# A change to a kernel

A Trainium2 kernel in Tile for eight cores. Each change is traced through the code before it is run; then its result is given, and at the end why.

## The inputs

From the reference program:

~~~python
D_MODEL = 1024
BATCH = 1
SEQ = 1024
DEPTH = 1
CHUNK = 64
N_MEM = 256
N_MIXERS = 3
MIXER_W = D_MODEL
GDN_DK = 128
GDN_DV = 128
GDN_HEADS = MIXER_W // GDN_DV
GDN_KW = GDN_HEADS * GDN_DK
GDN_VW = GDN_HEADS * GDN_DV
GDN_QKV = 2 * GDN_KW + GDN_VW
CONV_K = 4
ML_DQK = 64
ML_DV = 128
ML_HEADS = MIXER_W // ML_DV
ML_KW = ML_HEADS * ML_DQK
ML_VW = ML_HEADS * ML_DV
SB_DH = 64
SB_HEADS = MIXER_W // SB_DH
SB_W = SB_HEADS * SB_DH
SB_BLOCK = 128
MEM_HEADS = 4
MEM_DH = 128
MEM_W = MEM_HEADS * MEM_DH
MIX_W = MIXER_W + MEM_W
GDN_IN = GDN_QKV + GDN_VW + 2 * GDN_HEADS + MEM_W
ML_IN = 2 * ML_KW + 2 * ML_VW + 2 * ML_HEADS + MEM_W
SB_IN = 3 * SB_W + MEM_W
D_FF = -(-8 * D_MODEL // (3 * 256)) * 256
N_GDN = (DEPTH + 2) // N_MIXERS
N_ML = (DEPTH + 1) // N_MIXERS
N_SB = DEPTH // N_MIXERS
EPS = 1e-6
kernel_name = "hybrid_gdn_mlstm_stickbreak_mem_trunk"
_drawn_inputs = setup_float32
def setup_float32(seed: int = 0) -> dict:
    key = jax.random.key(0)
    ks = jax.random.split(key, 24)
    dt = jnp.exp(jax.random.uniform(ks[14], (N_GDN, GDN_HEADS), jnp.float32,
                                    minval=math.log(1e-3), maxval=math.log(1e-1)))
    return {
        "x": jax.random.normal(ks[0], (BATCH, SEQ, D_MODEL), jnp.float32),
        "mem": jax.random.normal(ks[1], (BATCH, N_MEM, D_MODEL), jnp.float32),
        "mem_norm": _gain(ks[2], (D_MODEL,)),
        "norm_pre_mix": _gain(ks[3], (DEPTH, D_MODEL)),
        "norm_post_mix": _gain(ks[4], (DEPTH, D_MODEL)),
        "norm_pre_ffn": _gain(ks[5], (DEPTH, D_MODEL)),
        "norm_post_ffn": _gain(ks[6], (DEPTH, D_MODEL)),
        "w_mem_kv": _w(ks[7], (DEPTH, D_MODEL, 2 * MEM_W), D_MODEL),
        "w_out": _w(ks[8], (DEPTH, MIX_W, D_MODEL), MIX_W),
        "w_ffn_in": _w(ks[9], (DEPTH, D_MODEL, 2 * D_FF), D_MODEL),
        "w_ffn_out": _w(ks[10], (DEPTH, D_FF, D_MODEL), D_FF),
        "gdn_w_in": _w(ks[11], (N_GDN, D_MODEL, GDN_IN), D_MODEL),
        "gdn_conv": _w(ks[12], (N_GDN, CONV_K, GDN_QKV), CONV_K),
        "gdn_a_log": jnp.log(jax.random.uniform(ks[13], (N_GDN, GDN_HEADS), jnp.float32, minval=1.0, maxval=16.0)),
        "gdn_dt_bias": dt + jnp.log(-jnp.expm1(-dt)),
        "gdn_out_norm": _gain(ks[15], (N_GDN, GDN_DV)),
        "ml_w_in": _w(ks[16], (N_ML, D_MODEL, ML_IN), D_MODEL),
        "ml_i_bias": 0.1 * jax.random.normal(ks[17], (N_ML, ML_HEADS), jnp.float32),
        "ml_f_bias": jax.random.uniform(ks[18], (N_ML, ML_HEADS), jnp.float32, minval=3.0, maxval=6.0),
        "ml_out_norm": _gain(ks[19], (N_ML, ML_DV)),
        "sb_w_in": _w(ks[20], (N_SB, D_MODEL, SB_IN), D_MODEL),
    }
def setup_float32(seed=0):
    import zlib
    import numpy as np
    out = dict(_drawn_inputs(seed))
    spreads = {}
    factors = {'mem_norm': 8.0,
     'norm_post_mix': 3.5,
     'norm_pre_ffn': 3.261,
     'norm_post_ffn': 16.415,
     'gdn_out_norm': 20.37}
    for name, (base, spread) in spreads.items():
        noise = np.random.default_rng([zlib.crc32(name.encode()), seed]).standard_normal(out[name].shape)
        drawn = base * np.exp(spread * noise) if base else spread * noise
        out[name] = __import__('jax').numpy.asarray(drawn.astype(out[name].dtype))
    for name, factor in factors.items():
        out[name] = (out[name] * factor).astype(out[name].dtype)
    return out
def setup_inputs():
    return {k: jnp.asarray(v).astype(jnp.bfloat16) for k, v in setup_float32(0).items()}
~~~

## The kernel

This version passes the check below. Parts that the changes do not touch are left out, as marked.

~~~python
from contextlib import ExitStack
import ml_dtypes
import numpy as np
import concourse.bass as bass
from concourse import mybir
from concourse.replica_groups import get_cc_xor_peer_info
BF = mybir.dt.bfloat16
F32 = mybir.dt.float32
AF = mybir.ActivationFunctionType
ALU = mybir.AluOpType
AX = mybir.AxisListType
EPS = 1e-6
GROUPS = [list(range(8))]
LEVELS = (2, 4, 8, 16, 32, 64)
R8 = ("core_a", "core_b", "hbm")
WF_KEEP = 2
def input_shard_spec():
    return {"x": (None, R8, None), "w_mem_kv": (None, None, R8)}
def _constants():
    i = np.arange(128)
    m, c = i[:, None], i[None, :]
    blocks = [
# ... lines 23 to 35 left out
def kernel(tc, ins, outs):
    nc = tc.nc
    out = outs[0]
    V, S, P, T = nc.vector, nc.scalar, nc.gpsimd, nc.tensor
# ... lines 40 to 49 left out
    ):
        ep_ = early_stack.enter_context(tc.sbuf_pool(name="early", bufs=1))
        def psum(shape=(128, 512), dt=F32, tag="ps"):
            return pp.tile(list(shape), dt, name=tag, tag=tag, bufs=4)
        pin = tc.keep_in_program_order
        def mmul(*a, **k):
            return tc.keep_in_program_order(T.matmul(*a, **k))
        def mtr(*a):
            return tc.keep_in_program_order(T.transpose(*a))
        def table(name):
            tc.keep_in_program_order(S.preload_act_table_set(name))
        table("natural_log_exp_and_others")
        def bc(ap, shape):
            return ap.to_broadcast(list(shape))
        def dma(dst, src):
            return tc.keep_in_program_order(nc.sync.dma_start(out=dst, in_=src))
        xo = kp.tile([128, 1024], BF, name="xo")
        dma(xo[:], ins["x"][0])
        ident_t = kp.tile([128, 128], BF, name="ident")
        dma(ident_t[:], const_d[:, 0:128])
        ident = ident_t[:]
        rows0 = kp.tile([8, 128], BF, name="rows0")
        dma(rows0[:], ins["norm_pre_mix"][0].rearrange("(k p) -> k p", p=128))
        rows = kp.tile([17, 128], BF, name="rows")
        rowc = kp.tile([12, 128], BF, name="rowc")
        wab = ep_.tile([128, 8, 16], BF, name="wab")
        dma(wab[:], ins["gdn_w_in"][0][:, 4096:4112].rearrange("(k p) c -> p k c", p=128))
        avec = kp.tile([128, 2, 8], BF, name="avec")
        xTp = [ep_.tile([128, 8, 2, 128], BF, name=f"xT{j}") for j in range(4)]
        wqs = [ep_.tile([128, 8, 128], BF, name=f"wq{s}") for s in range(4)]
        wsrc = ins["gdn_w_in"][0][:, 0:4096].rearrange("(k p) (s c) -> s p k c", p=128, s=4)
        def load_wq(s):
            dma(wqs[s][:], wsrc[s][:, :, bass.ds(pid * 128, 128)])
        cst = kp.tile([128, ncst, 128], BF, name="cst")
        triu_b, lst_b, ones_b, onesm_b, maskneg, maskT1 = (cst[:, j, :] for j in range(1, 7))
# ... lines 85 to 90 left out
        onesq = kp.tile([128, 128], BF, name="onesq")
        V.memset(onesq[:], 128.0 * EPS)
        epst = kp.tile([128, 2], F32, name="epst")
        V.memset(epst[:, 0:1], EPS)
        V.memset(epst[:, 1:2], 128.0 * EPS * EPS)
        mhalf = kp.tile([128, 4], F32, name="mhalf")
        V.memset(mhalf[:], -0.5)
        pr = [[ep_.tile([128, 3 + 512], BF, name=f"pr{s}{h}", tag=f"pr{s}{h}") for h in range(2)] for s in range(3)]
        for s in range(3):
            V.memset(pr[s][0][:, 0:3], 0.0)
        def rsqrt(dst, src, bias):
            S.activation(dst, src, AF.Ln, bias=bias)
            S.activation(dst, dst, AF.Exp, scale=-0.5)
        warm = psum(tag="acc")
        def keep_warm(n):
            for _ in range(n):
                mmul(warm[:], lhsT=onesq[:], rhs=bc(onesq[:].unsqueeze(1), (128, 4, 128)), start=True, stop=True)
# ... lines 108 to 110 left out
        g_pre = kp.tile([128, 8], F32, name="g_pre")
        V.tensor_copy(g_pre[:], gpp[:])
        xoT = [kp.tile([128, 4, 128], BF, name=f"xoT{j}") for j in range(2)]
        sq = wp.tile([128, 1024], BF, name="sq", tag="sq", bufs=1)
        ss = wp.tile([128, 2], F32, name="ss0", tag="ss0", bufs=1)
# ... lines 116 to 119 left out
        rs = wp.tile([128, 1], F32, name="rs", tag="rs", bufs=4)
        rsqrt(rs[:], ss[:, 0:1], ss[:, 1:2])
        xn = wp.tile([128, 1024], BF, name="xn", tag="xn")
# ... lines 123 to 139 left out
        negA = kp.tile([128, 8], F32, name="negA")
        S.activation(negA[:], avec[:, 0, :], AF.Exp)
        ya = kp.tile([128, 8], F32, name="ya")
        V.tensor_tensor(ya[:], abp[:, 0, :], avec[:, 1, :], ALU.add)
        nab = kp.tile([128, 2, 8], F32, name="nab")
        V.scalar_tensor_tensor(nab[:, 0, :], ya[:], -1.0, ya[:], ALU.mult, ALU.min)
        V.tensor_scalar(nab[:, 1, :], abp[:, 1, :], -1.0, None, ALU.mult)
        eab = kp.tile([128, 2, 8], F32, name="eab")
        S.activation(eab[:], nab[:], AF.Exp)
        lsp = kp.tile([128, 2, 8], F32, name="lsp")
        S.activation(lsp[:, 0, :], eab[:, 0, :], AF.Ln, bias=1.0)
        gb = kp.tile([128, 8, 2], F32, name="gb")
        V.tensor_scalar(eab[:, 1, :], eab[:, 1, :], 1.0, None, ALU.add)
        V.reciprocal(gb[:, :, 1], eab[:, 1, :])
        sp = kp.tile([128, 8], F32, name="sp")
        V.scalar_tensor_tensor(sp[:], ya[:], 0.0, lsp[:, 0, :], ALU.max, ALU.add)
        V.scalar_tensor_tensor(gb[:, :, 0], sp[:], -1.0, negA[:], ALU.mult, ALU.mult)
        gall = kp.tile([128, 8, 2], F32, name="gall")
# ... lines 158 to 170 left out
        cw = kp.tile([128, 12], F32, name="cw")
        V.tensor_copy(cw[:], cwp[:])
        vec = kp.tile([128, 17], F32, name="vec")
        g_ffn, g_mem, g_out = vec[:, 0:8], vec[:, 8:16], vec[:, 16:17]
        g, beta = gall[:, :, 0], gall[:, :, 1]
        ghi = kp.tile([128, 8], BF, name="ghi")
        V.tensor_copy(ghi[:], g)
        glo = kp.tile([128, 8], BF, name="glo")
        V.tensor_tensor(glo[:], g, ghi[:], ALU.subtract)
        gh, gl_, D, Eb = [], [], [None] * 2, [None] * 2
        for h in range(2):
            hs = slice(4 * h, 4 * h + 4)
            for src, lst in ((ghi, gh), (glo, gl_)):
                t = ep_.tile([128, 4, 128], BF, name="gt", tag="gt", bufs=4)
# ... lines 185 to 187 left out
        Enat = kp.tile([128, 8], F32, name="Enat")
        gl = kp.tile([128, 8], F32, name="gl")
        Dl = kp.tile([128, 8], F32, name="Dl")
        def gate_on(t, flag):
            P.tensor_copy(t, flag)
        xflag = xTp[3][0:1, 7, 0, 0:1]
        memt = ep_.tile([128, 2, 1024], BF, name="memt", tag="memt")
        wkv = ep_.tile([128, 8, 128], BF, name="wkv")
        wqm = ep_.tile([128, 8, 512], BF, name="wqm")
        wo = kp.tile([128, 12, 1024], BF, name="wo", tag="wo")
        wosrc = ins["w_out"][0].rearrange("(k p) c -> p k c", p=128)
        def load_wo(k0, k1):
            dma(wo[:, k0:k1, :], wosrc[:, k0:k1, :])
        gate_on(cst[0:1, 6, 0:1], xflag)
# ... lines 202 to 213 left out
        gpost = kp.tile([128, 2, 1024], BF, name="gpost")
        def load_wf(pool, i, flag=None):
            n = min(512, 2816 - 512 * i)
            t = pool.tile([128, 8, 2, n], BF, name=f"wf{i}", tag="rall" if i == 0 else f"wf{i}")
            if flag is not None:
                gate_on(t[0:1, 0, 0, 0:1], flag)
            for s in range(2):
                dma(t[:, :, s, :], fsrc[s][:, :, 512 * i:512 * i + n])
            return t
# ... lines 223 to 225 left out
        wf = [load_wf(kp, i) for i in range(WF_KEEP)]
        diag = ep_.tile([128, 12, 128], BF, name="diag")
        for j in (1, 4, 7, 10, 0, 3, 6, 9, 2, 5, 8, 11):
            S.mul(diag[:, j, :], ident, cw[:, j:j + 1])
        et = lambda shape, name, dt=BF: ep_.tile(list(shape), dt, name=name)
        H = [dict() for _ in range(2)]
        proj_ps = {}
        def project(s, h, q, k):
            if q == 0 and k == 0:
                proj_ps[s, h] = psum()
            mmul(proj_ps[s, h][:], lhsT=wqs[s][:, 2 * q + k, :], rhs=xTp[q][:, 4 * h:4 * h + 4, k, :],
                 start=q == 0 and k == 0, stop=q == 3 and k == 1)
        free = {"T": 0.0, "A": 0.0, "V": 0.0, "P": 0.0}
        banks = {"ps": [0.0] * 4, "acc": [0.0] * 4}
        events, segment = {}, {}
        def done(*name):
            segment["done"].append(name)
        def spawn(gen):
            segment["spawn"].append(gen)
        def rel(tag="ps"):
            segment["rel"].append(tag)
        def weave(tasks):
            live = []
            def step(x, t, eng, dur, value=None):
                segment.update(done=[], spawn=[], rel=[])
                got = x["gen"].send(value)
                new, marks, rels = segment["spawn"], segment["done"], segment["rel"]
                end = t + dur
                x["want"], x["ready"], x["last"] = got, end, eng
                for m in marks:
                    events[m] = (end, eng)
                for r in rels:
                    banks[r].append(end + 0.15)
                for g_ in new:
                    add(x["prio"], g_, end, eng)
            def add(prio, gen, t, eng):
                x = dict(prio=prio, gen=gen)
                live.append(x)
                try:
                    step(x, t, eng, 0.0)
                except StopIteration:
                    finish(x, t, eng)
            def finish(x, t, eng):
                live.remove(x)
                for m in segment["done"]:
                    events[m] = (t, eng)
                for r in segment["rel"]:
                    banks[r].append(t + 0.15)
                new = segment["spawn"]
                for g_ in new:
                    add(x["prio"], g_, t, eng)
            def hop(a, b):
                return 0.0 if a == b == "T" else 0.1 if a == b else 0.2 if "T" in (a, b) else 0.15
            def start(x, eng):
                return max(x["ready"] + hop(x["last"], eng), free[eng])
            for prio, gen in tasks:
                add(prio, gen, free["T"], "T")
            while live:
                for x in list(live):
                    while x["want"][0] not in ("T", "A", "V", "P", "AV") and x["want"] in events:
# ... lines 286 to 291 left out
                        except StopIteration:
                            finish(x, t, x["last"])
                            break
                best = None
                for x in live:
                    w = x["want"]
                    if w[0] not in ("T", "A", "V", "P", "AV"):
                        continue
                    if w[0] == "AV":
                        e, d = min((("A", w[1]), ("V", w[2])), key=lambda o: start(x, o[0]) + o[1])
                    else:
                        e, d = w[0], w[1]
                    s = start(x, e)
                    if e == "T" and len(w) > 2:
                        if not banks[w[2]]:
                            continue
                        s = max(s, min(banks[w[2]]))
                    x["cand"] = (s, e, d)
                    if best is None or (s, x["prio"]) < (best["cand"][0], best["prio"]):
                        best = x
                assert best is not None, [x["want"] for x in live]
                s, e, d = best["cand"]
                same = [x for x in live if x.get("cand") and x["cand"][1] == e and x["cand"][0] <= s + 0.05]
                x = min(same, key=lambda x: x["prio"])
                s, e, d = x["cand"]
                for y in live:
                    y["cand"] = None
                w = x["want"]
                if e == "T" and len(w) > 2:
                    banks[w[2]].remove(min(banks[w[2]]))
                free[e] = s + d
                try:
                    step(x, s, e, d, e)
                except StopIteration:
                    finish(x, s + d, e)
        def vop(*a, **k):
            return pin(V.tensor_tensor(*a, **k))
        def copy(eng, dst, src):
            return pin(S.copy(dst, src) if eng == "A" else V.tensor_copy(dst, src))
        def scaled(eng, dst, src, vec, n):
            if eng == "A":
                for i in range(n):
                    pin(S.mul(dst[:, i], src[:, i], vec[:, i:i + 1]))
            else:
                vop(dst, src, bc(vec.unsqueeze(2), tuple(dst.shape)), ALU.mult)
        def act(*a, **k):
            return pin(S.activation(*a, **k))
        def part(dst, src, *name):
            eng = yield ("AV", 0.27, 0.335)
            copy(eng, dst, src)
            done(*name)
        def whole(dst, src, *name):
            eng = yield ("AV", 0.48, 0.6)
            copy(eng, dst, src)
            done(*name)
        def decays():
            for h in range(2):
                hs = slice(4 * h, 4 * h + 4)
                def D_part(h=h, hs=hs):
                    yield ("gt", h)
                    yield ("T", 0.8, "acc")
                    dp = psum((128, 4, 128), tag="acc")
                    mmul(dp[:], lhsT=ident, rhs=bc(maskneg.unsqueeze(1), (128, 4, 128)), start=True, stop=False)
                    mmul(dp[:], lhsT=lst_b, rhs=gh[h][:], start=False, stop=False)
                    mmul(dp[:], lhsT=lst_b, rhs=gl_[h][:], start=False, stop=True)
                    d = ep_.tile([128, 4, 128], BF, name=f"D{h}")
                    D[h] = d
                    yield ("A", 0.54)
                    act(d[:], dp[:], AF.Exp)
                    act(Dl[:, hs], dp[:, :, 127], AF.Exp)
                    rel("acc")
                    done("D", h)
                def E_part(h=h, hs=hs):
                    yield ("gt", h)
                    yield ("T", 0.53, "acc")
                    ep = psum((128, 4, 128), tag="acc")
                    mmul(ep[:], lhsT=ones_b, rhs=gh[h][:], start=True, stop=False)
                    mmul(ep[:], lhsT=ones_b, rhs=gl_[h][:], start=False, stop=True)
                    e = ep_.tile([128, 4, 128], BF, name=f"Eb{h}")
                    Eb[h] = e
                    yield ("A", 0.54)
                    act(e[:], ep[:], AF.Exp)
                    act(gl[:, hs], ep[:, :, 127], AF.Exp)
                    rel("acc")
                    done("E", h)
                spawn(D_part())
                spawn(E_part())
            yield ("gt", 1)
            for h in range(2):
                yield ("D", h)
                yield ("E", h)
                yield ("k", h)
            yield ("T", 0.03, "acc")
            gnp = psum((128, 8), tag="acc")
            mmul(gnp[:], lhsT=triu_b, rhs=ghi[:], start=True, stop=False)
            mmul(gnp[:], lhsT=triu_b, rhs=glo[:], start=False, stop=True)
            yield ("A", 0.06)
            act(Enat[:], gnp[:], AF.Exp)
            rel("acc")
            yield ("A", 1.3)
            table("silu_and_others")
            done("silu_table")
        def silu_exp(dst, z, tag):
            yield ("A", 0.48)
            t = wp.tile([128, 512], F32, name="sgf", tag=tag, bufs=1)
            act(t[:], z, AF.Exp, scale=-1.0)
            yield ("A", 0.45)
            act(t[:], t[:], AF.Ln, bias=1.0)
            yield ("A", 0.45)
            act(t[:], t[:], AF.Exp, scale=-1.0)
            yield ("V", 0.6)
            vop(dst, z, t[:], ALU.mult)
            rel()
# ... lines 405 to 410 left out
            def halo():
                yield ("V", 0.07)
                pin(V.tensor_copy(pr[s][1][:, 0:3], p[:, 509:512]))
                done("halo", s)
# ... lines 415 to 436 left out
        def keys(h):
# ... lines 438 to 442 left out
            ksq = wp.tile([128, 4, 128], BF, name="ksq", tag="ksq")
# ... lines 444 to 456 left out
            sse = wp.tile([128, 4], F32, name="sse", tag="sse")
            rk2 = wp.tile([128, 4], F32, name="rk2", tag="rk2")
# ... lines 459 to 461 left out
            def small():
                yield ("P", 0.98)
                pin(P.tensor_tensor(d["rk"][:], sse[:], mhalf[:], ALU.pow))
                yield ("V", 0.08)
                vop(d["nk"][:], sse[:], d["rk"][:], ALU.mult)
                done("rk", h)
# ... lines 468 to 472 left out
            NT = d["NT"] = et((128, 4, 128), f"NT{h}")
# ... lines 474 to 478 left out
            XT = wp.tile([128, 4, 128], BF, name="XT", tag=f"XT{h}", bufs=1)
# ... lines 480 to 483 left out
            def late():
                yield ("V", 0.08)
                vop(d["br"][:], rk2[:], beta[:, hs], ALU.mult)
                done("br", h)
# ... lines 488 to 492 left out
            X = wp.tile([128, 4, 128], BF, name="X", tag=f"X{h}", bufs=1)
# ... lines 494 to 500 left out
            for li, s in enumerate(LEVELS):
# ... lines 502 to 509 left out
                M = wp.tile([128, 4, 128], BF, name="M", tag=f"M{h}", bufs=1)
# ... lines 511 to 525 left out
                if not last:
# ... lines 527 to 529 left out
                    X = wp.tile([128, 4, 128], BF, name="X", tag=f"X{h}", bufs=1)
# ... lines 531 to 535 left out
                XT = wp.tile([128, 4, 128], BF, name="XT", tag=f"XT{h}", bufs=1)
# ... lines 537 to 548 left out
        def masked():
            yield ("rk", 0)
            yield ("rk", 1)
            yield ("mem_rs",)
            for li in range(2, 6):
                for h in range(2):
                    yield ("NT", h)
                    yield ("P", 1.11)
                    t = ep_.tile([128, 4, 128], BF, name="NTm", tag=f"NTm{h}", bufs=3)
                    pin(P.tensor_tensor(t[:], H[h]["NT"][:], bc(cst[:, 11 + li, :].unsqueeze(1), (128, 4, 128)), ALU.mult))
                    H[h].setdefault("NTm", {})[li] = t
                    done("NTm", h, li)
            for nm in ("qg", "q2"):
                for h in range(2):
                    yield ("q", h)
                    yield ("P", 1.11)
                    d = H[h]
                    d[nm] = et((128, 4, 128), f"{nm}{h}")
                    pin(P.tensor_tensor(d[nm][:], d["q"][:], Eb[h][:] if nm == "qg" else d["q"][:], ALU.mult))
                    done(nm, h)
        def queries(h):
            d = H[h]
            d["q"] = et((128, 4, 128), f"q{h}")
            yield from conv_task(0, h, (1, 2, 3), d["q"][:])
            done("q", h)
            yield ("q", h)
        def attn(h):
            d, hs = H[h], slice(4 * h, 4 * h + 4)
            yield ("q", h)
            yield ("k", h)
            yield ("T", 0.27, "ps")
            p = psum((128, 4, 128))
            for n in range(4):
                mmul(p[:, n, :], lhsT=d["k"][:, n, :], rhs=d["q"][:, n, :], start=True, stop=True)
            yield ("V", 0.6)
            vop(d["kgp"][:, :, 1, :], p[:], D[h][:], ALU.mult)
            rel()
            yield ("T", 0.27, "ps")
            kps = psum((128, 4, 128), BF)
            for n in range(4):
                mtr(kps[:, n, :], d["k"][:, n, :], ident)
            d["vk"] = et((128, 4, 2, 128), f"vk{h}")
            eng = yield ("AV", 1.0, 0.6)
            scaled(eng, d["vk"][:, :, 1, :], kps[:], Enat[:, hs], 4)
            eng = yield ("AV", 1.0, 0.6)
            scaled(eng, d["kgp"][:, :, 0, :], kps[:], Dl[:, hs], 4)
            rel()
            done("kgp", h)
        def values(h):
            d = H[h]
            yield ("wq2",)
            vl = wp.tile([128, 4, 128], BF, name="vl", tag="vl")
            yield from conv_task(2, h, (0, 1, 2, 3), vl[:])
            done("v", h)
            yield ("rk", h)
            yield ("kgp", h)
            yield ("T", 0.27, "ps")
            vps_ = psum((128, 4, 128), BF)
            for n in range(4):
                mtr(vps_[:, n, :], vl[:, n, :], ident)
            eng = yield ("AV", 1.0, 0.6)
            scaled(eng, d["vk"][:, :, 0, :], vps_[:], d["nk"][:], 4)
            rel()
            done("vk", h)
        def exp_table():
            for h in range(2):
                yield ("q", h)
                yield ("v", h)
            yield ("A", 1.3)
            table("natural_log_exp_and_others")
            done("exp")
        def gate(h):
            d = H[h]
            yield ("wq3",)
            for j in range(8):
                yield ("T", 0.263) if j else ("T", 0.263, "ps")
                project(3, h, j // 2, j % 2)
            d["gz"] = et((128, 512), f"gz{h}")
            yield ("exp",)
            yield from silu_exp(d["gz"][:], proj_ps[3, h][:], ("sq", "sgf")[h])
            done("gz", h)
        st = {}
        yT = kp.tile([128, 1024], BF, name="yT", tag="yT")
        def solve(h, n2):
# ... lines 633 to 641 left out
            uw = ep_.tile([128, 515], BF, name=f"uw{h}{n2}", tag=f"pr{1 - n2}{h}")
# ... lines 643 to 650 left out
            AT = et((128, 2, 128), f"AT{h}{n2}")
            Qe = et((128, 2, 128), f"Qe{h}{n2}")
            def neg():
                eng = yield ("AV", 0.27, 0.335)
                pin(S.mul(AT[:], w[:, :, 0, :], -1.0) if eng == "A" else V.tensor_scalar(AT[:], w[:, :, 0, :], -1.0, None, ALU.mult))
                done("AT", h, n2)
# ... lines 657 to 664 left out
        def scan():
            for h, n2 in PAIRS:
# ... lines 667 to 671 left out
                for n in range(2):
# ... lines 673 to 681 left out
                    def output(h=h, n2=n2, n=n, c=c, kgp=kgp, uw=uw, Qe=Qe, prev=prev):
                        if n == 0:
                            yield ("T", 0.13, "acc")
                            H[h]["op", n2] = psum((128, 2, 128), tag="acc")
                        else:
                            yield ("T", 0.13)
                        op = H[h]["op", n2]
                        mmul(op[:, n, :], lhsT=uw[:, n, 0, :], rhs=kgp[:, 1, :], start=True, stop=c == 0)
                        if c > 0:
                            mmul(op[:, n, :], lhsT=prev["Sb"][:], rhs=Qe[:, n, :], start=False, stop=True)
                        done("op", h, n2, n)
                    spawn(output())
                    if c < 7:
                        Sb = wp.tile([128, 128], BF, name="Sb", tag="Sb", bufs=4)
                        S32 = wp.tile([128, 128], F32, name="S32", tag="S32", bufs=4)
# ... lines 697 to 699 left out
                        def full(c=c, sp_=sp_, S32=S32, prev=prev):
                            yield ("V", 0.27)
                            if c == 0:
                                pin(V.tensor_copy(S32[:], sp_[:]))
                            else:
                                pin(V.scalar_tensor_tensor(S32[:], prev["S32"][:], gl[:, c:c + 1], sp_[:], ALU.mult, ALU.add))
                            done("S32", c)
                            rel()
# ... lines 708 to 713 left out
        def emit(h, n2, ns=(0, 1)):
# ... lines 715 to 721 left out
            osq = wp.tile([128, 256], BF, name="osq", tag="osq", bufs=3)
# ... lines 723 to 728 left out
            rb = wp.tile([128, 256], F32, name="rb", tag="rb", bufs=3)
# ... lines 730 to 734 left out
            y1 = wp.tile([128, 256], BF, name="y1", tag="y1", bufs=3)
# ... lines 736 to 744 left out
        def mem_kv():
            yield ("memt",)
            memT = et((128, 8, 256), "memT")
            xns = {}
            def gain():
                yield ("T", 0.03, "acc")
                vps = psum((128, 17), BF, tag="acc")
                mtr(vps[:], rows[:], ident[0:17, 0:17])
                yield ("V", 0.08)
                pin(V.tensor_copy(vec[:], vps[:]))
                rel("acc")
                yield ("xn", 0)
                yield ("xn", 1)
                yield ("P", 1.85)
                pin(P.tensor_tensor(wkv[:], wkv[:], bc(g_mem.unsqueeze(2), (128, 8, 128)), ALU.mult))
                done("wkvg")
            def norm(n):
                src = memt[:, n, :]
                eng = yield ("AV", 1.04, 1.13)
                sq = xns[n] = wp.tile([128, 1024], BF, name="xn", tag="xn")
                ss = wp.tile([128, 1], F32, name="ss", tag="ss", bufs=4)
# ... lines 766 to 771 left out
                rs = wp.tile([128, 1], F32, name="rs", tag="rs", bufs=4)
# ... lines 773 to 793 left out
            for k in range(8):
                if k % 2 == 0:
                    yield ("T", 0.263) if k else ("T", 0.263, "ps")
                if k == 0:
                    kvp = psum((128, 256))
# ... lines 799 to 807 left out
            kva = mm["kva"] = ep_.tile([128, 8, 256], BF, name="kva", tag="memt")
# ... lines 809 to 812 left out
        def mem_q():
            yield ("wqm",)
            for j in range(4):
                for k in range(8):
                    if k % 4 == 0:
                        yield ("T", 0.263) if j or k else ("T", 0.263, "ps")
                        if j == k == 0:
                            qp = psum((128, 4, 128))
                    mmul(qp[:, j, :], lhsT=wqm[:, k, j * 128:(j + 1) * 128], rhs=xoT[k // 4][:, k % 4, :], start=k == 0, stop=k == 7)
            qm = mm["qm"] = et((128, 4, 128), "qm")
            eng = yield ("AV", 0.48, 0.6)
            pin(S.mul(qm[:], qp[:], 128.0 ** -0.5) if eng == "A" else V.tensor_scalar(qm[:], qp[:], 128.0 ** -0.5, None, ALU.mult))
            rel()
            done("qm")
        ym = kp.tile([128, 4, 128], BF, name="ym")
        def mem_v():
            yield ("kva",)
            yield ("T", 0.53, "ps")
            vmp = psum((128, 4, 2, 128), BF)
            for j in range(4):
                for n in range(2):
                    mtr(vmp[:, j, n, :], mm["kva"][:, 4 + j, n * 128:(n + 1) * 128], ident)
            vm = mm["vm"] = et((128, 4, 2, 128), "vm")
            eng = yield ("AV", 0.9, 0.6)
            copy(eng, vm[:], vmp[:])
            rel()
            done("vm")
        def mem_attend(j2):
            yield ("kva",)
            yield ("qm",)
            yield ("exp",)
            kva, qm = mm["kva"], mm["qm"]
            yield ("T", 0.27, "ps")
            scp = psum((128, 2, 256))
            for j in range(2):
                mmul(scp[:, j, :], lhsT=qm[:, 2 * j2 + j, :], rhs=kva[:, 2 * j2 + j, :], start=True, stop=True)
            nmx = wp.tile([128, 2], F32, name="nmx", tag="nmx")
            yield ("V", 0.6)
            pin(V.tensor_reduce(nmx[:], scp[:], AX.X, ALU.max, negate=True))
            ex = wp.tile([128, 2, 256], BF, name="ex", tag="ex")
            sm = wp.tile([128, 2], F32, name="sm", tag="sm")
# ... lines 854 to 857 left out
            rsm = wp.tile([128, 2], F32, name="rsm", tag="rsm")
            yield ("V", 0.08)
            pin(V.reciprocal(rsm[:], sm[:]))
            for j in range(2):
                yield ("V", 0.2)
                pin(V.tensor_scalar(ex[:, j, :], ex[:, j, :], rsm[:, j:j + 1], None, ALU.mult))
            yield ("vm",)
            yield ("T", 0.27, "ps")
            ptp = psum((128, 2, 2, 128), BF)
            for j in range(2):
                for n in range(2):
                    mtr(ptp[:, j, n, :], ex[:, j, n * 128:(n + 1) * 128], ident)
            pt = wp.tile([128, 2, 2, 128], BF, name="pt", tag="pt")
            eng = yield ("AV", 0.48, 0.335)
            copy(eng, pt[:], ptp[:])
            rel()
            yield ("T", 0.27, "ps")
            ymp = psum((128, 2, 128))
            for j in range(2):
# ... lines 877 to 880 left out
        yall = kp.tile([128, 8, 128], BF, name="yall")
        def heads_to_tokens():
            for h, n2, n in ((0, 0, 0), (0, 1, 0), (1, 0, 0), (1, 1, 0), (1, 1, 1)):
                yield ("yT", h, n2, n)
            yield ("P", 3.4)
            with tc.collective(replica_groups=GROUPS, shared_outs=[yall[:]], sems=1) as cc:
                inc = cc.remote_dma_broadcast_einops(yall[:], yT[:].rearrange("p (s f) -> p s f", s=8),
                                                     remote_sem=cc.sems[0], rearrange="R p S f -> S p R f")
                cc.wait_inc(cc.sems[0], inc, acquire=[yall[:]])
            done("yall")
        yo, left = {}, {0: 12, 1: 12}
        def w_out(need, src, k0, ks):
            for j in range(2):
                for k in ks:
                    for n in need:
                        yield n
                    yield ("T", 0.263) if left[j] < 12 else ("T", 0.263, "acc")
                    if left[j] == 12:
                        yo[j] = psum(tag="acc")
                    left[j] -= 1
                    mmul(yo[j][:], lhsT=src[:, k, :], rhs=wo[:, k0 + k, j * 512:(j + 1) * 512], start=left[j] == 11, stop=left[j] == 0)
        keep_warm(6)
        for s, q in ((1, 0), (0, 0), (1, 1), (1, 2), (1, 3)):
            for h in range(2):
                for k in range(2):
                    project(s, h, q, k)
        banks["ps"].clear()
        free.update(T=14.4, A=12.0, V=14.0, P=13.5)
        for name, t in (("gt0", 13.4), ("gt1", 14.0), ("wq2", 21.5), ("wq3", 23.0), ("memt", 18.6), ("wqm", 26.0)):
            events[(name[:2], int(name[2])) if name[:2] == "gt" else (name,)] = (t, "V")
        PAIRS = [(h, n2) for h in range(2) for n2 in range(2)]
        weave([(0.7, keys(0)), (0.75, keys(1)), (0.8, decays()), (3, queries(0)), (4, queries(1)), (2.5, mem_kv()),
               (5, values(0)), (6, values(1)), (4.5, attn(0)), (4.6, attn(1)), (0.1, masked()), (6.5, exp_table()),
               (0, scan()), (9, mem_q()), (12, mem_v())]
# ... lines 915 to 920 left out
        early_stack.close()
        lp = late_stack.enter_context(tc.sbuf_pool(name="late", bufs=1, reuse_waits="tile"))
        yflag = yall[0:1, 7, 0:1]
        wf.append(load_wf(lp, WF_KEEP))
        wf.append(load_wf(lp, WF_KEEP + 1, yflag))
        wf.extend(load_wf(lp, i) for i in range(WF_KEEP + 2, 6))
        def post_norm(ps2, gain, scratch):
            ssp = wp.tile([128, 2], F32, name="ssp", tag="ssp")
            junk = wp.tile([128, 512], BF, name="junk", tag="junk", bufs=1)
            pg = []
            for j in range(2):
                S.activation(junk[:], ps2[j][:], AF.Square, scale=1.0 / 32.0, accum_out=ssp[:, j:j + 1])
                if j == 0:
                    V.tensor_scalar(ssp[:, 0:1], ssp[:, 0:1], EPS, None, ALU.add)
                t = wp.tile([128, 512], F32, name="pg", tag=f"pg{j}", bufs=1)
                V.tensor_tensor(t[:], ps2[j][:], gain[:, j * 512:(j + 1) * 512], ALU.mult)
                pg.append(t)
            r = wp.tile([128, 1], F32, name="rpn", tag="rpn")
            rsqrt(r[:], ssp[:, 1:2], ssp[:, 0:1])
            return pg, r
        w2 = []
        w2src = ins["w_ffn_out"][0].rearrange("(k p) d -> p k d", p=128)
        for j in range(2):
            t = (lp, kp)[j].tile([128, 11, 1024], BF, name=f"w2{j}", tag=("w20", "wo")[j])
            dma(t[:], w2src[:, 11 * j:11 * j + 11, :])
            w2.append(t)
        pg, r = post_norm(yo, gpost[:, 0, :], None)
        hb = lp.tile([128, 1024], BF, name="hb")
        uT = [lp.tile([128, 4, 128], BF, name=f"uT{j}") for j in range(2)]
        for j in range(2):
            js = slice(512 * j, 512 * j + 512)
            V.scalar_tensor_tensor(hb[:, js], pg[j][:], r[:], xo[:, js], ALU.mult, ALU.add)
            tp = psum((128, 4, 128), BF)
            for k in range(4):
                mtr(tp[:, k, :], hb[:, 512 * j + 128 * k:512 * j + 128 * k + 128], ident)
            V.tensor_tensor(uT[j][:], tp[:], bc(g_ffn[:, 4 * j:4 * j + 4].unsqueeze(2), (128, 4, 128)), ALU.mult)
        sq = wp.tile([128, 1024], BF, name="sq", tag="sq", bufs=1)
        rs = wp.tile([128, 1], F32, name="rs", tag="rs", bufs=4)
        S.activation(sq[:], hb[:], AF.Square, scale=1.0 / 32.0, accum_out=rs[:])
        rsqrt(rs[:], rs[:], epst[:, 0:1])
        hres = lp.tile([128, 1024], F32, name="hres")
        for j in range(2):
            js = slice(512 * j, 512 * j + 512)
            V.scalar_tensor_tensor(hres[:, js], pg[j][:], r[:], xo[:, js], ALU.mult, ALU.add)
        aT = []
        pend = []
        def act_T(f, a):
            tp = psum((128, 2, 128), BF)
            for j in range(2):
                mtr(tp[:, j, :], a[:, j * 128:(j + 1) * 128], ident)
            t = lp.tile([128, 2, 128], BF, name=f"aT{f}")
            V.tensor_copy(t[:], tp[:])
            aT.append(t)
        for f in range(11):
            fp = psum((128, 2, 256))
            w, c0 = wf[f // 2], 256 * (f % 2)
            for k in range(8):
                mmul(fp[:], lhsT=uT[k // 4][:, k % 4, :], rhs=w[:, k, :, c0:c0 + 256], start=k == 0, stop=k == 7)
            sg = wp.tile([128, 256], BF, name="sg", tag="sg")
            S.activation(sg[:], fp[:, 0, :], AF.Silu, scale=rs[:])
            a = wp.tile([128, 256], BF, name="a", tag="a")
            V.scalar_tensor_tensor(a[:], fp[:, 1, :], rs[:], sg[:], ALU.mult, ALU.mult)
            if pend:
                act_T(*pend.pop())
            pend.append((f, a))
        table("natural_log_exp_and_others")
        fo = [psum(tag="acc"), psum(tag="acc")]
        def ffn2(j, k):
            mmul(fo[j][:], lhsT=aT[k // 2][:, k % 2, :], rhs=w2[k // 11][:, k % 11, j * 512:(j + 1) * 512],
                     start=k == 0, stop=k == 21)
        for k in range(11):
            for j in range(2):
                ffn2(j, k)
            if pend:
                act_T(*pend.pop())
        for j in range(2):
            for k in range(11, 22):
                ffn2(j, k)
        pg, r = post_norm(fo, gpost[:, 1, :], None)
        res = kp.tile([128, 1024], BF, name="res", tag="yT")
        for j in range(2):
            js = slice(512 * j, 512 * j + 512)
            V.scalar_tensor_tensor(res[:, js], pg[j][:], r[:], hres[:, js], ALU.mult, ALU.add)
        rall = kp.tile([128, 2, 8, 512], BF, name="rall", tag="rall")
        for j in range(2):
            P.memset(rall[:, j, 1:8, :], 0.0)
        with tc.collective(replica_groups=GROUPS, shared_outs=[rall[:]], sems=2) as cc:
            for arm in tc.SwitchCoreId([mybir.EngineType.Pool], n=512):
                first = arm.logical - arm.logical % 8
                r = arm.logical - first
                if r:
                    to = get_cc_xor_peer_info(arm.logical, r, node_id_4=arm.node_id_4)
                    for j in range(2):
                        cc.remote_dma(rall[:, j, r, :], res[:, 512 * j:512 * j + 512], remote_sem=cc.sems[j],
                                      pid=to.peer_pid, routing_id=to.peer_routing_id, dma_engine_mask=to.peer_dma_mask)
                else:
                    cc.wait_entry_barrier(synchronizes=[rall[:]])
                    total = sum(bin(get_cc_xor_peer_info(first + q, q, node_id_4=arm.node_id_4).peer_dma_mask).count("1")
# ... lines 1019 to 1022 left out
        for j in range(2):
            js = slice(512 * j, 512 * j + 512)
            dma(orows[:, 0, js], res[:, js])
        for j in range(2):
            js = slice(512 * j, 512 * j + 512)
            dma(orows[:, 1:8, js], rall[:, j, 1:8, :])
~~~

## The check

Each version is built for the chip and then run in the instruction-level simulator with its race detector on. The run must end, and the outputs must be finite and agree with the reference within bounds. A version can fail by a data race, a semaphore race, a deadlock, NaN or inf, wrong values, a read of memory that it has not written, or a refusal by the build. The simulator fills memory that was never written with NaN and refuses most reads of bytes that still belong to an earlier tile. Tile gives a tile its slot at its first write; tiles of one tag take their slots in the order in which the code first writes them, while other ready work may be reordered; a deadlock over slots is found when the kernel is built. The race detector takes semaphore waits and drains, with what follows from them, as order. Queue order serves between TensorE's matmuls and transposes, except in the row-tile case below; on another engine it does not order a compute instruction's write after an earlier compute instruction's read, whatever the distance. It also counts as data races, when nothing orders them, two engines on one PSUM bank and 32-partition quadrant, reads included; two matmuls from different row tiles of one tiling mode into one bank and quadrant; and two Pool instructions in which different Q7 cores both read or both write the same 16 partitions, the cores being counted from each operand's start partition. A wait on an engine's compute instruction covers its earlier compute instructions. Most reads of SBUF or PSUM bytes last written under another tensor's name are refused, padding included.

## Change 1, to the kernel above

~~~diff
--- before.py
+++ after.py
@@ -320,6 +320,7 @@
                 if e == "T" and len(w) > 2:
                     banks[w[2]].remove(min(banks[w[2]]))
                 free[e] = s + d
+                print("W", round(s,2), e, x["prio"], x["gen"].__name__, x["gen"].gi_yieldfrom.__name__ if x["gen"].gi_yieldfrom else "", w, free["T"])
                 try:
                     step(x, s, e, d, e)
                 except StopIteration:
@@ -820,8 +821,10 @@
                             qp = psum((128, 4, 128))
                     mmul(qp[:, j, :], lhsT=wqm[:, k, j * 128:(j + 1) * 128], rhs=xoT[k // 4][:, k % 4, :], start=k == 0, stop=k == 7)
             qm = mm["qm"] = et((128, 4, 128), "qm")
-            eng = yield ("AV", 0.48, 0.6)
-            pin(S.mul(qm[:], qp[:], 128.0 ** -0.5) if eng == "A" else V.tensor_scalar(qm[:], qp[:], 128.0 ** -0.5, None, ALU.mult))
+            for j in (slice(0, 2), slice(2, 4)):
+                eng = yield ("AV", 0.27, 0.335)
+                pin(S.mul(qm[:, j], qp[:, j], 128.0 ** -0.5) if eng == "A" else
+                    V.tensor_scalar(qm[:, j], qp[:, j], 128.0 ** -0.5, None, ALU.mult))
             rel()
             done("qm")
         ym = kp.tile([128, 4, 128], BF, name="ym")
@@ -888,17 +891,18 @@
                                                      remote_sem=cc.sems[0], rearrange="R p S f -> S p R f")
                 cc.wait_inc(cc.sems[0], inc, acquire=[yall[:]])
             done("yall")
-        yo, left = {}, {0: 12, 1: 12}
+        yo, left = [None] * 3, [12] * 3
         def w_out(need, src, k0, ks):
-            for j in range(2):
+            for j, (a, b) in enumerate(COLS):
                 for k in ks:
                     for n in need:
                         yield n
-                    yield ("T", 0.263) if left[j] < 12 else ("T", 0.263, "acc")
+                    dur = 0.263 * (b - a) / 512
+                    yield ("T", dur) if left[j] < 12 else ("T", dur, "acc")
                     if left[j] == 12:
-                        yo[j] = psum(tag="acc")
+                        yo[j] = psum((128, b - a), tag="acc")
                     left[j] -= 1
-                    mmul(yo[j][:], lhsT=src[:, k, :], rhs=wo[:, k0 + k, j * 512:(j + 1) * 512], start=left[j] == 11, stop=left[j] == 0)
+                    mmul(yo[j][:], lhsT=src[:, k, :], rhs=wo[:, k0 + k, a:b], start=left[j] == 11, stop=left[j] == 0)
         keep_warm(6)
         for s, q in ((1, 0), (0, 0), (1, 1), (1, 2), (1, 3)):
             for h in range(2):
@@ -908,6 +912,7 @@
         free.update(T=14.4, A=12.0, V=14.0, P=13.5)
         for name, t in (("gt0", 13.4), ("gt1", 14.0), ("wq2", 21.5), ("wq3", 23.0), ("memt", 18.6), ("wqm", 26.0)):
             events[(name[:2], int(name[2])) if name[:2] == "gt" else (name,)] = (t, "V")
+        COLS = ((0, 512), (512, 768), (768, 1024))
         PAIRS = [(h, n2) for h in range(2) for n2 in range(2)]
         weave([(0.7, keys(0)), (0.75, keys(1)), (0.8, decays()), (3, queries(0)), (4, queries(1)), (2.5, mem_kv()),
                (5, values(0)), (6, values(1)), (4.5, attn(0)), (4.6, attn(1)), (0.1, masked()), (6.5, exp_table()),
@@ -924,19 +929,17 @@
         wf.append(load_wf(lp, WF_KEEP))
         wf.append(load_wf(lp, WF_KEEP + 1, yflag))
         wf.extend(load_wf(lp, i) for i in range(WF_KEEP + 2, 6))
-        def post_norm(ps2, gain, scratch):
-            ssp = wp.tile([128, 2], F32, name="ssp", tag="ssp")
+        def post_norm(ps, gain):
+            ssp = wp.tile([128, 3], F32, name="ssp", tag="ssp")
             junk = wp.tile([128, 512], BF, name="junk", tag="junk", bufs=1)
-            pg = []
-            for j in range(2):
-                S.activation(junk[:], ps2[j][:], AF.Square, scale=1.0 / 32.0, accum_out=ssp[:, j:j + 1])
-                if j == 0:
-                    V.tensor_scalar(ssp[:, 0:1], ssp[:, 0:1], EPS, None, ALU.add)
-                t = wp.tile([128, 512], F32, name="pg", tag=f"pg{j}", bufs=1)
-                V.tensor_tensor(t[:], ps2[j][:], gain[:, j * 512:(j + 1) * 512], ALU.mult)
-                pg.append(t)
+            pg = wp.tile([128, 1024], F32, name="pg", tag="pg", bufs=1)
+            for j, (a, b) in enumerate(COLS):
+                S.activation(junk[:, 0:b - a], ps[j][:], AF.Square, scale=1.0 / 32.0, accum_out=ssp[:, j:j + 1])
+                if j == 1:
+                    V.scalar_tensor_tensor(ssp[:, 0:1], ssp[:, 0:1], EPS, ssp[:, 1:2], ALU.add, ALU.add)
+                V.tensor_tensor(pg[:, a:b], ps[j][:], gain[:, a:b], ALU.mult)
             r = wp.tile([128, 1], F32, name="rpn", tag="rpn")
-            rsqrt(r[:], ssp[:, 1:2], ssp[:, 0:1])
+            rsqrt(r[:], ssp[:, 2:3], ssp[:, 0:1])
             return pg, r
         w2 = []
         w2src = ins["w_ffn_out"][0].rearrange("(k p) d -> p k d", p=128)
@@ -944,63 +947,73 @@
             t = (lp, kp)[j].tile([128, 11, 1024], BF, name=f"w2{j}", tag=("w20", "wo")[j])
             dma(t[:], w2src[:, 11 * j:11 * j + 11, :])
             w2.append(t)
-        pg, r = post_norm(yo, gpost[:, 0, :], None)
+        pg, r = post_norm(yo, gpost[:, 0, :])
         hb = lp.tile([128, 1024], BF, name="hb")
-        uT = [lp.tile([128, 4, 128], BF, name=f"uT{j}") for j in range(2)]
-        for j in range(2):
-            js = slice(512 * j, 512 * j + 512)
-            V.scalar_tensor_tensor(hb[:, js], pg[j][:], r[:], xo[:, js], ALU.mult, ALU.add)
-            tp = psum((128, 4, 128), BF)
-            for k in range(4):
-                mtr(tp[:, k, :], hb[:, 512 * j + 128 * k:512 * j + 128 * k + 128], ident)
-            V.tensor_tensor(uT[j][:], tp[:], bc(g_ffn[:, 4 * j:4 * j + 4].unsqueeze(2), (128, 4, 128)), ALU.mult)
-        sq = wp.tile([128, 1024], BF, name="sq", tag="sq", bufs=1)
-        rs = wp.tile([128, 1], F32, name="rs", tag="rs", bufs=4)
-        S.activation(sq[:], hb[:], AF.Square, scale=1.0 / 32.0, accum_out=rs[:])
-        rsqrt(rs[:], rs[:], epst[:, 0:1])
+        uT = [lp.tile([128, 2, 128], BF, name=f"uT{j}") for j in range(4)]
+        hsq = lp.tile([128, 8, 128], BF, name="hsq")
+        for j in (0, 1, 3, 2):
+            js = slice(256 * j, 256 * j + 256)
+            (P if j == 3 else V).scalar_tensor_tensor(hb[:, js], pg[:, js], r[:], xo[:, js], ALU.mult, ALU.add)
+        for j in range(4):
+            tp = psum((128, 2, 128), BF)
+            for k in range(2):
+                mtr(tp[:, k, :], hb[:, 256 * j + 128 * k:256 * j + 128 * k + 128], ident)
+            if j % 2:
+                V.tensor_tensor(uT[j][:], tp[:], bc(g_ffn[:, 2 * j:2 * j + 2].unsqueeze(2), (128, 2, 128)), ALU.mult)
+            else:
+                for k in range(2):
+                    S.mul(uT[j][:, k, :], tp[:, k, :], g_ffn[:, 2 * j + k:2 * j + k + 1])
+            S.activation(hsq[:, 2 * j:2 * j + 2, :], tp[:], AF.Square)
+        aT = []
+        rsb = lp.tile([128, 128], F32, name="rsb")
+        for i in range(6):
+            nb = 4 if i < 5 else 2
+            gu = [psum((128, nb, 128)) for _ in range(2)]
+            w = wf[i]
+            order = [(x, b, k) for x in range(2) for b in range(nb) for k in range(8)]
+            if i == 0:
+                order = [(x, b, k) for x in range(2) for k in range(8) for b in range(nb)]
+            for x, b, k in order:
+                if i == 0 and (x, b, k) == (1, 0, 0):
+                    rbp = psum((128, 128), tag="acc")
+                    for kk in range(8):
+                        mmul(rbp[:], lhsT=onesm_b, rhs=hsq[:, kk, :], start=kk == 0, stop=kk == 7)
+                mmul(gu[x][:, b, :], lhsT=w[:, k, x, b * 128:(b + 1) * 128], rhs=uT[k // 2][:, k % 2, :],
+                     start=k == 0, stop=k == 7, skip_group_check=i == 0)
+            if i == 0:
+                S.activation(rsb[:], rbp[:], AF.Ln, scale=1.0 / 8.0, bias=epst[:, 0:1])
+                S.activation(rsb[:], rsb[:], AF.Exp, scale=-0.5)
+            sc = bc(rsb[:].unsqueeze(1), (128, nb, 128))
+            sg = wp.tile([128, 4, 128], BF, name="sg", tag="sg")
+            V.tensor_tensor(sg[:, 0:nb], gu[0][:], sc, ALU.mult)
+            S.activation(sg[:, 0:nb], sg[:, 0:nb], AF.Silu)
+            t = lp.tile([128, nb, 128], BF, name=f"aT{i}")
+            V.tensor_tensor(t[:], gu[1][:], sc, ALU.mult)
+            V.tensor_tensor(t[:], t[:], sg[:, 0:nb], ALU.mult)
+            aT.append(t)
         hres = lp.tile([128, 1024], F32, name="hres")
         for j in range(2):
             js = slice(512 * j, 512 * j + 512)
-            V.scalar_tensor_tensor(hres[:, js], pg[j][:], r[:], xo[:, js], ALU.mult, ALU.add)
-        aT = []
-        pend = []
-        def act_T(f, a):
-            tp = psum((128, 2, 128), BF)
-            for j in range(2):
-                mtr(tp[:, j, :], a[:, j * 128:(j + 1) * 128], ident)
-            t = lp.tile([128, 2, 128], BF, name=f"aT{f}")
-            V.tensor_copy(t[:], tp[:])
-            aT.append(t)
-        for f in range(11):
-            fp = psum((128, 2, 256))
-            w, c0 = wf[f // 2], 256 * (f % 2)
-            for k in range(8):
-                mmul(fp[:], lhsT=uT[k // 4][:, k % 4, :], rhs=w[:, k, :, c0:c0 + 256], start=k == 0, stop=k == 7)
-            sg = wp.tile([128, 256], BF, name="sg", tag="sg")
-            S.activation(sg[:], fp[:, 0, :], AF.Silu, scale=rs[:])
-            a = wp.tile([128, 256], BF, name="a", tag="a")
-            V.scalar_tensor_tensor(a[:], fp[:, 1, :], rs[:], sg[:], ALU.mult, ALU.mult)
-            if pend:
-                act_T(*pend.pop())
-            pend.append((f, a))
+            V.scalar_tensor_tensor(hres[:, js], pg[:, js], r[:], xo[:, js], ALU.mult, ALU.add)
         table("natural_log_exp_and_others")
-        fo = [psum(tag="acc"), psum(tag="acc")]
+        fo = [psum((128, b - a), tag="acc") for a, b in COLS]
         def ffn2(j, k):
-            mmul(fo[j][:], lhsT=aT[k // 2][:, k % 2, :], rhs=w2[k // 11][:, k % 11, j * 512:(j + 1) * 512],
-                     start=k == 0, stop=k == 21)
-        for k in range(11):
-            for j in range(2):
-                ffn2(j, k)
-            if pend:
-                act_T(*pend.pop())
-        for j in range(2):
-            for k in range(11, 22):
-                ffn2(j, k)
-        pg, r = post_norm(fo, gpost[:, 1, :], None)
+            a, b = COLS[j]
+            mmul(fo[j][:], lhsT=aT[k // 4][:, k % 4, :], rhs=w2[k // 11][:, k % 11, a:b], start=k == 0, stop=k == 21)
+        for k in range(20):
+            ffn2(0, k)
+        for k in range(16):
+            ffn2(1, k)
+        for k in range(20, 22):
+            ffn2(0, k)
+        for k in range(16, 22):
+            ffn2(1, k)
+        for k in range(22):
+            ffn2(2, k)
+        pg, r = post_norm(fo, gpost[:, 1, :])
         res = kp.tile([128, 1024], BF, name="res", tag="yT")
-        for j in range(2):
-            js = slice(512 * j, 512 * j + 512)
-            V.scalar_tensor_tensor(res[:, js], pg[j][:], r[:], hres[:, js], ALU.mult, ALU.add)
+        for a, b, e in ((0, 512, V), (768, 1024, P), (512, 768, V)):
+            e.scalar_tensor_tensor(res[:, a:b], pg[:, a:b], r[:], hres[:, a:b], ALU.mult, ALU.add)
         rall = kp.tile([128, 2, 8, 512], BF, name="rall", tag="rall")
         for j in range(2):
             P.memset(rall[:, j, 1:8, :], 0.0)
~~~

### Trace

1. The diff, hunk by hunk.
 - `weave`: a host-side `print` before `step`.
 - `mem_q`: the evacuation of `qp` into `qm` becomes two half copies on ACT or DVE.
 - `w_out`: `yo` and `left` become lists of three. Column pieces come from `COLS`, with three "acc" tiles where there were two.
 - `COLS` is set before `weave`.
 - `post_norm`: `ssp` is [128,3] and `pg` is one [128,1024] F32 tile of tag "pg", bufs=1.
 - Middle: `hb` is built in four quarters, one on Pool. There are four `uT` tiles, squares in `hsq`, and a matmul `rbp` ("acc") that gives `rsb`.
 - FFN in: feature-major output `gu` (two "ps" tiles per i), with `aT{i}` as [128,nb,128]. For i == 0 the loop order differs and `skip_group_check` is passed.
 - FFN out: three `fo` tiles in "acc". `res` is written in three pieces, one on Pool.

2. Does the `print` break the build? `x["gen"].gi_yieldfrom` is read before `send`. It is None or a generator from a `yield from`, and a generator has `__name__`. `w` and `free["T"]` are plain values. It emits no instruction.

3. `qm` halves: `qm[:, j]` and `qp[:, j]` with `slice(0,2)` and `slice(2,4)` cover blocks 0-3 once each. `eng` may differ between halves, so ACT and DVE may read one bank. Tile serialises two engines on one bank of a tensor. `rel()` and `done("qm")` follow both halves. This closes.

4. Is `COLS` bound when `w_out` runs? `w_out` is a generator whose body starts only inside `weave`, and `COLS = ...` stands above the `weave` call. The widths are 512, 256 and 256. Each `left[j]` counts 12 down to 0, so start is at `left[j] == 11` and stop at 0. The `wo` slice `a:b` runs to 1024, its full width.
 "acc" banks: `yo` now keeps three of four, and `warm` uses the tag earlier. `scan` also takes "acc". Whether one remaining bank can starve `emit` or `scan` depends on left-out lines (scan, emit, 915 to 920), so this is not decided here.

5. `post_norm`: ACT writes `ssp` columns 0, 1 and 2. At j == 1 column 0 becomes (s0 + EPS) + s1. `rsqrt(r[:], ssp[:, 2:3], ssp[:, 0:1])` takes Ln(s2 + bias) and Exp of -0.5 times that, so r = (s0+s1+s2+EPS)^-0.5. `junk[:, 0:b - a]` fits in 512. Correct. The second call rewrites `pg` (bufs=1), and the last reads of the first one are the `hres` instructions, which the code places before it.

6. `hb` quarters: the order 0, 1, 3, 2 covers 0-1023. The Pool quarter reads `pg`, `r` and `xo`, all in SBUF, and writes SBUF, so Pool's lack of PSUM access is not touched. The transposes read quarters 0 to 3, and Tile waits on Pool's write. `uT[j]` holds model blocks 2j and 2j+1, and the gain columns are `2 * j + k`, which agrees. `g_ffn` is used as a per-partition scalar. `hsq` blocks 2j and 2j+1 are written for all j before `rbp` reads kk = 0..7.

7. Statistics: `rbp` sums h squared over partitions and kk through `onesm_b`, then scales by 1/8. That is the mean if `onesm_b` holds 1/128; its value is in `_constants`, left out. The result is per token along the free dimension on every partition, which suits a [feature, token] `gu`. `rsb` is written at the end of i = 0, before the first `sc` read.

8. FFN geometry: i = 0..4 gives 4 blocks each and i = 5 gives 2, 22 in all. `aT[k // 4][:, k % 4, :]` addresses k = 0..21, the last as `aT[5][:, 1]`. `w[:, k, x, b*128:...]` has n = 512, and 256 for i = 5. These agree. Each DVE op on `gu` has a single PSUM input.

9. Are the accumulation groups sound? For i >= 1 the order is x, b, k: block b runs k = 0..7 to the end before b+1 starts in the same bank. A later `start` clears bits only of finished columns and leaves data. Sound.

10. For i = 0, `order = [(x, b, k) for x in range(2) for k in range(8) for b in range(nb)]`. `gu[0]` is [128,4,128] F32, 2048 bytes, one whole bank, and all four quadrants are written. The Trainium skill (PSUM) states that a matmul with the first flag clears the written bits of the whole 2 KiB bank in the quadrants it writes, and that a matmul without it overwrites where the bit is clear. By hand, with `start=k == 0`:
 - k=0, b=0: clear the bank, write columns 0-127, set their bits.
 - k=0, b=1: clear the bank, including 0-127, then set 128-255.
 - k=0, b=2: clear, set 256-383.
 - k=0, b=3: clear, set 384-511.
 - k=1, b=0: start False, bits of 0-127 clear, so it overwrites; the k=0 product is lost and the bits are set.
 - k=1, b=1 and b=2: the same loss.
 - k=1, b=3: bits set, adds properly.
 - k=4: all bits set, all four add. k=7 likewise.
 The final result for blocks 0, 1, 2 is the sum over k = 1..7 and for block 3 over k = 0..7. `gu[1]` suffers the same after `rbp`, which sits in its own bank. `skip_group_check=i == 0` names a check being skipped; it does not alter the flags.

11. Size of the error: 384 of 2816 hidden features lose one eighth of the contraction in both gate and up. Each such preactivation is off by about sqrt(1/8), near 35 percent, and the product by around half. Over 384/2816 of the energy that gives roughly 15 to 20 percent of the FFN output, which the post norm carries on with a gain raised by 16.4. Nothing becomes NaN: every column is written before it is read.

12. The rest: the `fo` tiles lie in three banks, so interleaving `ffn2(0, ·)` and `ffn2(1, ·)` clears nothing of the other. `ffn2` covers k = 0..21 for each j, with start first and stop last. `res` pieces cover 0-1023, and Pool reads SBUF only. The `sq`, `a` and old `aT` tiles go; `hsq` (2 KiB) and `rsb` (512 B) come. Growth is small and the total cannot be formed.

13. Weighing: the lost k=0 products in step 10 are certain on every schedule, since TensorE writes land in issue order. The "acc" pressure of step 4 remains only a possibility in unseen lines. The forecast is a run that ends with finite but wrong outputs.

Verdict before the run: it gives wrong values (chance of passing: 4 in 100).

### Result

The version was refused by the build.

~~~text
ValueError: I-1289: Engine Pool is invalid for TensorScalarPtr instruction. Must be DVE. A scalar_tensor_tensor runs only on the Vector engine (DVE), and the compiler refuses the program. Use nc.vector.scalar_tensor_tensor
~~~

## Trying a fix

Message I-1289 refuses a scalar_tensor_tensor on Pool, built as TensorScalarPtr, which must be DVE. Change 1 emits it there twice: `(P if j == 3 else V)` for the last quarter of `hb`, and the entry `(768, 1024, P)` of the `res` loop. Both operate on SBUF only, so the engine's instruction set is the fault, not memory access. A repair can issue both on `V`, keeping the column pieces and their orders. The refusal also hides step 10's loss: for i == 0, four `start=k == 0` flags hit one bank before k = 1. The k-outer order can stay if only b == 0 starts: it clears the bank, and b = 1..3 at k = 0 find clear bits and overwrite. Block-by-block order would cure that too, but drop the k-outer order.

~~~diff
--- before.py
+++ after.py
@@ -954,5 +954,5 @@
         for j in (0, 1, 3, 2):
             js = slice(256 * j, 256 * j + 256)
-            (P if j == 3 else V).scalar_tensor_tensor(hb[:, js], pg[:, js], r[:], xo[:, js], ALU.mult, ALU.add)
+            V.scalar_tensor_tensor(hb[:, js], pg[:, js], r[:], xo[:, js], ALU.mult, ALU.add)
         for j in range(4):
             tp = psum((128, 2, 128), BF)
@@ -980,5 +980,5 @@
                         mmul(rbp[:], lhsT=onesm_b, rhs=hsq[:, kk, :], start=kk == 0, stop=kk == 7)
                 mmul(gu[x][:, b, :], lhsT=w[:, k, x, b * 128:(b + 1) * 128], rhs=uT[k // 2][:, k % 2, :],
-                     start=k == 0, stop=k == 7, skip_group_check=i == 0)
+                     start=k == 0 and (i > 0 or b == 0), stop=k == 7, skip_group_check=i == 0)
             if i == 0:
                 S.activation(rsb[:], rbp[:], AF.Ln, scale=1.0 / 8.0, bias=epst[:, 0:1])
@@ -1013,6 +1013,6 @@
         pg, r = post_norm(fo, gpost[:, 1, :])
         res = kp.tile([128, 1024], BF, name="res", tag="yT")
-        for a, b, e in ((0, 512, V), (768, 1024, P), (512, 768, V)):
-            e.scalar_tensor_tensor(res[:, a:b], pg[:, a:b], r[:], hres[:, a:b], ALU.mult, ALU.add)
+        for a, b in ((0, 512), (768, 1024), (512, 768)):
+            V.scalar_tensor_tensor(res[:, a:b], pg[:, a:b], r[:], hres[:, a:b], ALU.mult, ALU.add)
         rall = kp.tile([128, 2, 8, 512], BF, name="rall", tag="rall")
         for j in range(2):
~~~

Both refused instructions now run on DVE, over the same columns. In `gu[0]` and `gu[1]` of i = 0 one start clears each bank, and every block then sums k = 0..7; later i keep one start per block. Open risks are SBUF space for `hsq`, `rsb` and the larger `sg`, the three "acc" banks of `yo` against left-out lines, and the value of `onesm_b`. None shows as a definite fault, so a pass is more likely than not. Chance of passing: 76 in 100.

The patched version was refused by the build.

~~~text
ValueError: Not enough space for pool "late" with 94 kb per partition, max_allocated=0 in MemoryType.SB. There was 93.78125 kb per partition left
Pool allocated at kernel.py:927
~~~

### A second try, on top of the first

The Pool refusal is gone, and a space fault that it hid now shows: pool "late" asks for 94 kb and 93.78125 kb is left, 224 bytes short. Per partition in KiB, `wf2` to `wf5` take 56, `w20` 22, `hb` 2, the `uT` tiles 2, `hsq` 2, `rsb` 0.5, the `aT` tiles 5.5 and `hres` 4: 94 in all. Change 1 moved the squares from the `wp` tile `sq` into a new `hsq` in `lp`. A repair must free at least 224 bytes without growing another pool. The `sq` slot of `wp` is already 2048 bytes, exactly the size of `hsq`, and its printed users, `sq` and the `sgf` of gate 0, come earlier. Taking tag "sq" there with bufs=1 costs nothing and brings "late" to 92, whereas shrinking `rsb` or `hres` would cost precision.

~~~diff
--- before.py
+++ after.py
@@ -951,5 +951,5 @@
         hb = lp.tile([128, 1024], BF, name="hb")
         uT = [lp.tile([128, 2, 128], BF, name=f"uT{j}") for j in range(4)]
-        hsq = lp.tile([128, 8, 128], BF, name="hsq")
+        hsq = wp.tile([128, 8, 128], BF, name="hsq", tag="sq", bufs=1)
         for j in (0, 1, 3, 2):
             js = slice(256 * j, 256 * j + 256)
~~~

"late" drops to 92 kb against 93.78125 left, and `wp` does not grow, since its "sq" slot already holds [128, 1024] BF. The new slot wait is on `sgf` of gate 0, whose last read precedes the FFN by data flow, as the kernel's own second `sq` did. All of `hsq` is written before `rbp` reads it. Still unproven are the "acc" tag against left-out lines, and the simulator's numbers for i = 0. Chance of passing: 80 in 100.

The patched version passed the check.

The run confirms that the four patched places, three of the first try and one of the second, together pass; the patched version was not run on a chip. The patch cures both refusals. No run tested the `start` hunk alone. It gives up Pool's share of `hb` and `res`; a `P.tensor_tensor` multiply and add would be another way, not tried here. The first try named SBUF space as an open risk, and that risk was the second refusal. The second try counted only printed users of tag "sq"; what left-out lines do with it is borne out by the run alone.

## Why change 1 failed

Two refusals decide the case. The first rule is the message's own: a `scalar_tensor_tensor` exists only on the Vector engine. The kernel before the change kept every printed one on `V`, and the compute instructions that its printed lines give to `P` are only `tensor_copy`, `tensor_tensor` and `memset`.

The second rule is that a pool's tiles of different tags, placed without `offset=`, must fit together in the space that the other open pools leave. Before the change the squares shared a slot of `wp`, and pool "late" held neither `hsq` nor `rsb`.

On a chip. The build refuses this version, so no program exists and nothing reaches a chip.

The trace in hindsight. Step 6 went wrong: for the Pool quarter it checked only that operands lie in SBUF ("so Pool's lack of PSUM access is not touched"). Step 12 repeated it with "Pool reads SBUF only". Neither asked whether Pool has the instruction. The first new `P` use was a hint to stop, though the rule itself is stated only in the message.

Step 12 also called the growth small and said that "the total cannot be formed". The total of pool "late" can be formed from printed lines: it grows from 91.5 to 94 KiB. The space left for it cannot. The step set the departing `sq` against the new tiles, but the slot of tag "sq" lies in `wp` and stays, since the first `sq` and the `sgf` of gate 0 still use it.

Step 10's finding stands by the PSUM page's zero-region rule, but no run shows it: the only version with the unmended flags was refused by the build. The patched version keeps the k-outer order and starts each bank once, and it passed with right values, as that rule predicts. Step 11's error sizes are estimates, not run. Step 13's forecast of a run that ends with wrong outputs was false: the build refused the version before any value could be computed.

To carry over. When a change moves an instruction to another engine, check that the engine accepts that instruction, not only that it can reach the memory: here `scalar_tensor_tensor` is refused on Pool, while `tensor_tensor` is not. When it adds tiles, sum the pool that receives them.
